# A change to a kernel

A Trainium2 kernel in raw Bass. Each change is traced through the code before it is run; then its result is given, and at the end why.

## The inputs

From the reference program:

~~~python
D_MODEL = 1024
BATCH = 1
SEQ = 512
DEPTH = 2
HEAD_DIM = 64
SWA_HEADS = 6
SWA_WIDTH = SWA_HEADS * HEAD_DIM
DILATED_BRANCHES = ((128, 1), (512, 4), (2048, 16))
SWA_BLOCK = 128
S5_CHANNELS = 256
S5_GROUP = 16
S5_GROUPS = S5_CHANNELS // S5_GROUP
S5_STATE = 64
S5_DT_MIN = 1e-3
S5_DT_MAX = 1e-1
MLA_HEADS = 6
MLA_NOPE = 64
MLA_ROPE = 32
MLA_QK = MLA_NOPE + MLA_ROPE
MLA_V = 64
MLA_WIDTH = MLA_HEADS * MLA_V
MLA_Q_LORA = 256
MLA_KV_LORA = 128
ROPE_THETA = 10000.0
ATTN_BLOCK = 128
D_MIX = SWA_WIDTH + S5_CHANNELS + MLA_WIDTH
IN_SPLITS = (SWA_WIDTH, SWA_WIDTH, SWA_WIDTH, S5_CHANNELS, MLA_Q_LORA, MLA_KV_LORA, MLA_ROPE)
IN_COLS = 3 * SWA_WIDTH + S5_CHANNELS + MLA_Q_LORA + MLA_KV_LORA + MLA_ROPE
T5_BUCKETS = 32
T5_MAX_DISTANCE = 2048
PEER_KEYS = 128
PEER_EXPERTS = PEER_KEYS * PEER_KEYS
PEER_HEADS = 8
PEER_TOPK = 16
PEER_DKEY = 256
PEER_BLOCK = 128
EPS = 1e-6
kernel_name = "hybrid_swa_s5_mla_peer_trunk"
~~~

The reference program's inputs, by name, type and shape:

~~~text
x: float32 [1, 512, 1024]
c: float32 [1, 1024]
w_in: float32 [2, 1024, 1824]
w_out: float32 [2, 1024, 1024]
mix_gain: float32 [2, 1024]
norm1_gain: float32 [2, 1024]
norm2_gain: float32 [2, 1024]
w_ada: float32 [2, 1024, 6144]
b_ada: float32 [2, 6144]
rel_bias: float32 [6, 32]
swa_q_gain: float32 [2, 64]
swa_k_gain: float32 [2, 64]
mla_q_lora_gain: float32 [2, 256]
mla_kv_lora_gain: float32 [2, 128]
w_uq: float32 [2, 256, 576]
w_ukv: float32 [2, 128, 768]
mla_q_gain: float32 [2, 96]
mla_k_gain: float32 [2, 96]
s5_a_re: float32 [2, 16, 64]
s5_a_im: float32 [2, 16, 64]
s5_b_re: float32 [2, 16, 64, 16]
s5_b_im: float32 [2, 16, 64, 16]
s5_c_re: float32 [2, 16, 16, 64]
s5_c_im: float32 [2, 16, 16, 64]
s5_d: float32 [2, 256]
s5_log_dt: float32 [2, 16]
w_glu: float32 [2, 256, 256]
b_glu: float32 [2, 256]
peer_wq: float32 [2, 1024, 2048]
peer_subkeys: float32 [2, 8, 2, 128, 128]
peer_u: float32 [2, 16384, 1024]
peer_v: float32 [2, 16384, 1024]
~~~

## The kernel

This version passes the check below. Parts that the changes do not touch are left out, as marked.

~~~python
import math
from contextlib import ExitStack
import numpy as np
import concourse.bass as bass
from concourse import mybir
ALU = mybir.AluOpType
ACT = mybir.ActivationFunctionType
AX = mybir.AxisListType
F32 = mybir.dt.float32
I32 = mybir.dt.int32
U32 = mybir.dt.uint32
P = 128
D = 1024
KD = D // P
S = 512
T = S // P
DEPTH = 2
TILES = DEPTH * T
# ... lines 19 to 22 left out
GROUPS = 16
STATE = 64
GC = 16
SJ = GROUPS * STATE // P
# ... lines 27 to 31 left out
KVLORA = 128
KEYS = 128
EXPERTS = KEYS * KEYS
# ... lines 35 to 42 stand in the diff
EPS = 1e-6
BUCKETS = 32
MAXDIST = 2048
# ... lines 46 to 49 left out
GELU_S = math.sqrt(0.044715)
GELU_T = math.sqrt(2.0 / math.pi)
ROUND = 1.5 * 2.0 ** 23
# ... lines 53 to 71 stand in the diff
                  / np.float32(math.log(MAXDIST / 16)) * np.float32(16)).astype(np.int32)
    bucket = np.where(dist < 16, dist, np.minimum(large, BUCKETS - 1))
    mult = sum(((dist >= 0) & (dist % dil == 0) & (dist <= window)).astype(np.float32)
               for window, dil in BRANCHES)
    rows = np.zeros((BUCKETS + 2, TOEP), np.float32)
    for b in range(BUCKETS):
        rows[b] = (bucket == b) & (dist >= 0)
    rows[BUCKETS] = np.where(mult > 0, np.log(np.maximum(mult, 1)), NEG)
# ... lines 80 to 85 left out
    pack = np.zeros((P, CPW), np.float32)
    pack[:, CP_EYE:CP_EYE + P] = np.eye(P)
    pack[::32, CP_SEL:CP_SEL + P] = 1.0
    pack[:, CP_COS:CP_COS + T * HALFR] = np.cos(ang).astype(np.float32).reshape(T, P, HALFR).transpose(1, 0, 2).reshape(P, -1)
    pack[:, CP_SIN:CP_SIN + T * HALFR] = np.sin(ang).astype(np.float32).reshape(T, P, HALFR).transpose(1, 0, 2).reshape(P, -1)
    means = [1 / HD] * 12 + [1 / QLORA, 1 / KVLORA, 1 / ROPE] + [1 / NOPE] * 6 + [1 / ROPE] * 6 + [1 / NOPE] * 6 + \
# ... lines 92 to 98 stand in the diff
    }
class Link:
    def __init__(self, eng, own):
        self.eng, self.own, self.count = eng, own, {}
    def mark(self, ins, sem=None):
        sem = sem or self.own
        n = self.count[sem.name] = self.count.get(sem.name, 0) + 1
        ins.then_inc(sem, 1)
        return n
    def __call__(self, ins, sem=None):
        n = self.mark(ins, sem)
        self.eng.wait_ge(sem or self.own, n)
class Feed:
    def __init__(self, work):
        self.work = work
        self.due = next(work, None)
    def upto(self, step):
        while self.due is not None and self.due <= step:
            self.due = next(self.work, None)
ADA_IN = {0: (0, 1, 2, 4, 3), 1: (5,), T - 1: (0, 1), T: (2, 4, 3), T + 1: (5,)}
# ... lines 119 to 134 stand in the diff
    order = []
    for j in range(TILES):
        ada = [("ada", l, 4 * r + c) for l, r in ada_rows(j) for c in range(4)]
        wi = [("wi", j, i) for i in range(8)]
        if j == 0:
            order += ada[:8] + wi + ada[8:9] + [("glu", j, 0), ("uk", j, 0)] + ada[9:18]
        else:
            order += wi + ada + [("glu", j, 0), ("uk", j, 0)]
        order += [("wo", j, i) for i in range(4)] + (ada[18:] if j == 0 else []) + [("wq", j, i) for i in range(8)]
    return order
def build(nc, a, out):
    outer = ExitStack()
    with outer:
        def sem(name):
            return outer.enter_context(nc.semaphore(name))
        top = FLOOR
        def place(name, shape, dt=F32, offset=None):
            nonlocal top
            size = -(-4 * math.prod(shape[1:]) // 32) * 32
            if offset is None:
                offset = top
                top += size
            assert offset + size <= CEILING, (name, offset, size)
            return nc.alloc_sbuf_tensor_at(name, shape, dt, offset=offset)
        ringbuf = place("ringbuf", [P, RING, 2 * D])
        MOD = place("MOD", [P, 4, D])
# ... lines 161 to 163 left out
        HT = place("HT", [P, KD, P])
        KTS = place("KTS", [P, 3, S])
        KTM = place("KTM", [QK, HEADS, S])
        VS = place("VS", [P, T, SWA])
        VM = place("VM", [P, T, SWA])
        BW = place("BW", [P, 2, 2, P])
# ... lines 170 to 184 stand in the diff
        MODC = place("MODC", [P, 2, 2, KD])
        MAG = place("MAG", [P, DEPTH, SJ])
        CAR = place("CAR", [P, 2, SJ])
        V0 = place("V0", [P, 24])
        RS = place("RS", [P, 24])
        NT = place("NT", [P, 24])
        VN = place("VN", [P, 2])
        RN = place("RN", [P, 2])
# ... lines 193 to 200 stand in the diff
        base = top
        ZB = [place(f"ZB{i}", [P, 4, P], offset=base + 2048 * i) for i in range(7)]
        YT, SQ5, G5, YB = (place(s, [P, 2, P], offset=base + 1024 * i) for i, s in enumerate(("YT", "SQ5", "G5", "YB")))
        PB = place("PB", [P, 2, S], offset=base)
        PT = place("PT", [P, 2, S], offset=base + 4096)
        BM = place("BM", [P, 2, S], offset=base + 8192)
        QTS = place("QTS", [P, 3, P], offset=base + 12288)
        SQ = place("SQ", [P, D], offset=base + 14336)
        QTM = place("QTM", [QK, HEADS, P], offset=base + 14336)
        CT = place("CT", [P, 3, P], offset=base + 18432)
        QM = place("QM", [P, HEADS, QK], offset=base + 19968)
        KC = place("KC", [P, HEADS, QK], offset=base + 22272)
        UT = place("UT", [P, 2, P], offset=base + 24576)
        PRJ = place("PRJ", [P, 1184], offset=base + 25600)
        R7 = place("R7", [P, 7, ROPE], offset=base + 30336)
        HM = place("HM", [P, D], offset=base + 31232)
        KR = place("KR", [P, 1, ROPE], offset=base + 35328)
# ... lines 218 to 244 stand in the diff
        xmid = nc.dram_tensor("xmid", (TILES, P, D), F32, kind="Internal").ap()
        xend = nc.dram_tensor("xend", (T, P, D), F32, kind="Internal").ap()
        dve_step, act_step, route_step = sem("dve_step"), sem("act_step"), sem("route_step")
        consts, bias_in, lp_in, s5b_in, gb_in = (sem(s) for s in ("consts", "bias_in", "lp_in", "s5b_in", "gb_in"))
        rel_in, bias_rows, bias_copied, bias_stored, skew_in, exp_c, cbc_in = (
            sem(s) for s in ("rel_in", "bias_rows", "bias_copied", "bias_stored", "skew_in", "exp_c", "cbc_in"))
        w_in = [sem(f"w_in{b}") for b in range(2 + FIRST)]
        sk_in = [sem(f"sk_in{b}") for b in range(2)]
# ... lines 253 to 259 stand in the diff
        u_ev, bu_mm, rotated, prod, y_mm, s5_y, s5_sq, s5_z, s5_th, s5_g, s5_gate, s5_yb = (
            sem(f"s5_{s}") for s in ("u_ev", "bu_mm", "rotated", "prod", "y_mm", "y", "sq", "z", "th", "g", "gate", "yb"))
        yb_tp, yb_ev, wi_ev = sem("yb_tp"), sem("yb_ev"), sem("wi_ev")
        sq_c, sq_q, at_rs, cn, cq_tp, ct_ev, swa_n, swa_tp, swa_ev, sq3, v_ev, prep_used, mla_n, mla_tp, mla_ev = (
            sem(f"at_{s}") for s in ("sq_c", "sq_q", "rs", "cn", "cq_tp", "ct_ev", "swa_n", "swa_tp", "swa_ev", "sq3",
                                     "v_ev", "prep_used", "mla_n", "mla_tp", "mla_ev"))
        lg, lmax, pexp, ptp, pev, omm, at_fin = (sem(f"at_{s}") for s in ("lg", "lmax", "pexp", "ptp", "pev", "omm", "fin"))
        mx_ss, mx_rs, mx_n, mx_tp, mx_ev, wo_res = (sem(f"mx_{s}") for s in ("ss", "rs", "n", "tp", "ev", "res"))
        n2_ss, n2_h, n2_tp, n2_ev = (sem(f"n2_{s}") for s in ("ss", "h", "tp", "ev"))
        q_mm, q_ev, s_ev, s_mm = sem("q_mm"), sem("q_ev"), sem("s_ev"), sem("s_mm")
        g_in, g_exp, idx_done = sem("g_in"), sem("g_exp"), sem("idx_done")
        dotted, squared, gated, diag_in, summed = (sem(f"v_{s}") for s in ("dotted", "squared", "gated", "diag_in", "summed"))
        sides_a, sides_d, folded, x_done = (sem(f"f_{s}") for s in ("sides_a", "sides_d", "folded", "x_done"))
        order = chunk_order()
        number = {c: n for n, c in enumerate(order)}
        ada_number = {c: m for m, c in enumerate(x for x in order if x[0] == "ada")}
        first = number[("wi", 1, 0)]
        slot, turn, before, held = [], [], [], {}
# ... lines 278 to 285 left out
        def ada_done(l, r):
            return ada_number[("ada", l, 4 * r + 3)] + 1
        def sp_program(sp):
            stores = {"xm": 0, "xf": 0}
            def chunk(c):
                kind, j, i = c
                n = number[c]
                if before[n] is not None:
# ... lines 294 to 300 stand in the diff
                    src, w = a["p_glu"][l], 2 * S5C
                elif kind == "uk":
                    src, w = a["p_uk"][l], UKW
                else:
                    src, w = a[f"p_{kind}"][l, :, i * CHUNK:(i + 1) * CHUNK], CHUNK
                sp.dma_start(weights(n)[:, 0:w], src).then_inc(w_in[slot[n]], 16)
            def keys(j, i):
                m = PH * j + i
                if m >= 2:
                    sp.wait_ge(s_mm, m - 1)
                sp.dma_start(SKT[:, m % 2, :], a["p_sk"][j // T, :, i * WIDE:(i + 1) * WIDE]).then_inc(sk_in[m % 2], 16)
            def load_s5(l):
                sp.dma_start(S5P[:, :, :].rearrange("p i j -> p (i j)"), a["p_s5a"][l]).then_inc(s5b_in, 16)
# ... lines 314 to 325 left out
            sp.dma_start(ccol[:, 0, :], a["c"].rearrange("a (k p) -> p (a k)", p=P),
                         allow_slow_non_contiguous=True).then_inc(consts, 16)
            sp.dma_start(CPK[:, :], a["c_pack"]).then_inc(consts, 16)
            sp.dma_start(sel[BUCKETS:BUCKETS + 2, :], a["c_sel"][BUCKETS:BUCKETS + 2, :]).then_inc(rel_in, 16)
            sp.dma_start(sel[0:BUCKETS, HEADS:HEADS + 1], a["c_sel"][0:BUCKETS, HEADS:HEADS + 1],
                         allow_slow_non_contiguous=True).then_inc(rel_in, 16)
            sp.dma_start(sel[0:BUCKETS, 0:HEADS], a["rel_bias"].rearrange("h b -> b h"),
# ... lines 333 to 338 stand in the diff
            load_s5(0)
            for i in range(2, 6):
                chunk(order[i])
# ... lines 342 to 352 left out
            for j in range(TILES):
                l, t = divmod(j, T)
                mine = order[number[("wi", j, 0)]:number[("wo", j, 2)]]
                if j == 0:
                    mine = order[16:24]
# ... lines 358 to 408 left out
                if j + 1 < TILES:
                    sp.wait_ge(xm_out, 16 * (j + 1))
                    if j + 1 < T:
                        src = a["x"][0, (j + 1) * P:(j + 2) * P, :]
                    else:
                        sp.wait_ge(xf_out, 16 * (j + 2 - T))
                        src = xend[j + 1 - T]
                    sp.dma_start(XM[:, :], src).then_inc(xm_in, 16)
            store_f(TILES - 2)
            load_f(TILES - 1)
            store_f(TILES - 1)
            sp.wait_ge(xf_out, 16 * TILES)
        def pool_program(pool):
# ... lines 422 to 429 stand in the diff
                if n >= RING:
                    pool.wait_ge(summed, n - RING + 1)
                pool.indirect_dma_start(
                    out=ring[n % RING], out_offset=None, in_=table,
                    in_offset=bass.IndirectOffsetOnAxis(ap=IDX[:, k % 2, s:s + 1], axis=0)).then_inc(ring_in[n % RING], 16)
        def pe_program(pe):
            def ada(chunks, step, bank=4):
                def combine(c):
                    m, r = ada_number[c], c[2] // 4
                    pe.wait_ge(ad_ev, m + 1)
                    if m >= 1:
                        pe.wait_ge(ad_out, m)
                    if r < 2:
                        for h in range(2):
                            last = pe.matmul(PS[:, bank + 1, 2 * h:2 * h + 2], ADP[:, h * P:(h + 1) * P], SEL[:, 0:2],
                                             start=True, stop=True)
                    else:
                        last = pe.matmul(PS[:, bank + 1, 0:WIDE], SEL, ADP[:, :], start=True, stop=True)
                    last.then_inc(ad_mm, 1)
                for i, c in enumerate(chunks):
                    yield step + i // 2
                    n, m = number[c], ada_number[c]
# ... lines 452 to 462 stand in the diff
                for h in range(2):
                    for c in range(2):
                        last = pe.transpose(PS[:, 6 + h, c * P:(c + 1) * P],
                                            BBS[:, c, 4 * h:4 * h + 4, :].rearrange("p j g -> p (j g)"), eye)
                    last.then_inc(bw_tp, 1)
            def tile(j):
# ... lines 469 to 472 left out
                pe.wait_ge(q_ev, PH * j) if j else pe.wait_ge(ad_out, 8)
# ... lines 474 to 480 left out
                pe.wait_ge(n1_ev, KD * (j + 1))
# ... lines 482 to 486 left out
                last.then_inc(w_done, 1)
# ... lines 488 to 494 left out
                if j >= 1:
                    pe.wait_ge(s_ev, PH * j)
# ... lines 497 to 506 left out
                for i in range(1, 8):
# ... lines 508 to 517 left out
                    last.then_inc(w_done, 1)
# ... lines 519 to 536 left out
                if more:
                    pe.wait_ge(ad_out, ada_number[more[-1]] + 1)
# ... lines 539 to 556 left out
                last.then_inc(w_done, 1)
# ... lines 558 to 571 left out
                last.then_inc(w_done, 1)
# ... lines 573 to 641 left out
                for i in range(4):
# ... lines 643 to 645 left out
                    if i == 0:
                        pe.wait_ge(bw_ev, 2 * (l + 2 if j == T - 1 else l + 1))
                        pe.wait_ge(mx_ev, KD * (j + 1))
# ... lines 649 to 654 left out
                    last.then_inc(w_done, 1)
# ... lines 656 to 665 left out
                def score(i):
                    m = PH * j + i
                    pe.wait_ge(q_ev, m + 1)
# ... lines 669 to 673 left out
                    last.then_inc(s_mm, 1)
                for i in range(PH):
# ... lines 676 to 678 left out
                    pe.wait_ge(q_ev, m - 1) if i >= 2 else pe.wait_ge(n2_ev, 2 * (j + 1))
# ... lines 680 to 684 left out
                    last.then_inc(w_done, 1)
# ... lines 686 to 689 left out
            def background():
# ... lines 691 to 696 left out
                pe.wait_ge(cbc_in, 1)
# ... lines 698 to 700 left out
            def pair(k, i):
# ... lines 702 to 707 left out
                for c in range(2):
                    for q in range(2):
                        row = ring[(n + q) % RING]
# ... lines 711 to 718 left out
            def fold_sides(k):
                pe.wait_ge(sides_a, k + 1)
                pe.wait_ge(sides_d, k + 1)
                pe.wait_ge(s_ev, PH * min(k + 2, TILES))
# ... lines 723 to 736 left out
            fold_sides(TILES - 1)
        def act_program(act):
            link = Link(act, act_step)
            def ada_ev(chunks, step, bank=4):
# ... lines 741 to 747 stand in the diff
                    if r == 4:
                        continue
                    act.wait_ge(ad_mm, m + 1)
                    if r < 2:
                        act.activation(MODC[:, l, r, 2 * at_:2 * at_ + 2], PS[:, bank + 1, 0:4:2], ACT.Copy).then_inc(ad_out, 1)
                    else:
                        act.activation(MOD[:, (2, 4, 3, 5).index(r), at_ * WIDE:(at_ + 1) * WIDE], PS[:, bank + 1, 0:WIDE],
                                       ACT.Copy).then_inc(ad_out, 1)
            def setup(l):
                dt, tmp, w, sn, s2 = (K5[:, i, :] for i in range(5))
                act.wait_ge(s5b_in, 64 * (l + 1))
                act.activation(dt, S5P[:, 2, :], ACT.Exp).then_inc(k_act, 1)
# ... lines 760 to 766 left out
                act.wait_ge(tab_f, l + 1)
                link(act.activation(CS[:, :, :], SN[:, :, :], ACT.Sin, scale=TWO_PI / 2))
                act.activation(SN[:, :, :], SN[:, :, :], ACT.Sin, scale=TWO_PI).then_inc(tab, 1)
# ... lines 770 to 777 stand in the diff
                    act.wait_ge(bw_tp, 2 * l + h + 1)
                    act.activation(BW[:, :, h, :], PS[:, 6 + h, 0:2 * P], ACT.Copy).then_inc(bw_ev, 1)
            def head(j, step):
                l = j // T
                if step == 0:
# ... lines 783 to 786 left out
                elif step == 1:
                    act.wait_ge(n1_rs, j + 1)
                    act.activation(HM[:, :], XM[:, :], ACT.Copy, scale=RN[:, 0:1]).then_inc(n1_h, 1)
                elif step == 2:
                    if j:
                        act.wait_ge(w_done, number[("wq", j - 1, 7)] + 1)
                    act.wait_ge(modc, l + 1)
# ... lines 794 to 798 left out
                elif step == 3:
                    act.wait_ge(w_done, number[("wi", j, 0)] + 1)
                    if j >= 2:
                        act.wait_ge(folded, j - 1)
                    act.activation(UT[:, :, :].rearrange("p h n -> p (h n)"), PS[:, 4, 0:WIDE], ACT.Copy).then_inc(u_ev, 1)
            def tile(j):
# ... lines 805 to 822 stand in the diff
                    bw_evac(0)
                    side = ada_ev([("ada", 0, 4 * r + c) for r in (2, 4, 3) for c in range(4)], 0, 0)
                    next(side)
                for i in range(1, 8):
                    yield at(j, 6 + i)
                    w = PIECES[i][1]
                    act.wait_ge(w_done, number[("wi", j, i)] + 1)
# ... lines 830 to 837 left out
                    act.activation(dst, PS[:, 4 + i % 2, 0:w], ACT.Copy).then_inc(wi_ev, 1)
# ... lines 839 to 859 left out
                for c, lo, hi in ((12, 768, 1024), (13, 1024, 1152)):
                    act.activation(PRJ[:, lo:hi], PRJ[:, lo:hi], ACT.Copy, scale=RS[:, c:c + 1]).then_inc(cn, 1)
# ... lines 862 to 873 left out
                act.wait_ge(w_done, number[("glu", j, 0)] + 1)
# ... lines 875 to 879 left out
                act.wait_ge(w_done, number[("uk", j, 0)] + 1)
                act.activation(VM[:, t, :], PS[:, 7, 0:384], ACT.Copy).then_inc(v_ev, 1)
                for bank, lo, w in ((4, 0, 384), (5, 384, 192), (6, 576, 384)):
                    act.activation(SQ[:, lo:lo + w], PS[:, bank, 0:w], ACT.Square).then_inc(sq3, 1)
                yield at(j, 17)
                act.wait_ge(yb_tp, j + 1)
                act.activation(HM[:, SWA:SWA + S5C], PS[:, 7, 0:WIDE], ACT.Copy, scale=0.25).then_inc(yb_ev, 1)
# ... lines 887 to 900 left out
                def evac(i):
# ... lines 902 to 905 left out
                    act.activation(PT[:, i % 2, 0:width], PS[:, 6, 0:width], ACT.Copy).then_inc(pev, 1)
# ... lines 907 to 925 left out
                for c, lo, hi in ((0, 0, SWA), (1, SWA, SWA + S5C), (2, SWA + S5C, D)):
                    act.activation(HM[:, lo:hi], HM[:, lo:hi], ACT.Copy, scale=RS[:, c:c + 1]).then_inc(mx_n, 1)
# ... lines 928 to 944 left out
                for b in range(2):
                    act.wait_ge(n2_tp, 2 * j + b + 1)
                    act.activation(HT[:, 4 * b:4 * b + 4, :].rearrange("p k n -> p (k n)"), PS[:, 4 + b, :],
                                   ACT.Copy).then_inc(n2_ev, 1)
                def score_ev(i):
# ... lines 950 to 970 stand in the diff
                next(first8)
                head(0, 0)
# ... lines 973 to 976 left out
                next(tables0)
                for _ in range(5):
# ... lines 979 to 989 stand in the diff
                for q in range(2):
                    th = link.mark(act.activation(TH[:, b, q:q + 1], SQY[:, b, q:q + 1], ACT.Tanh,
                                                  scale=Y[:, b, q:q + 1], bias=Y[:, b, q:q + 1]))
                act.wait_ge(gated, m + 1)
                act.wait_ge(act_step, th)
                for q in range(2):
                    w = link.mark(act.activation(W[:, b, q:q + 1], TH[:, b, q:q + 1], ACT.Identity,
# ... lines 997 to 1004 left out
            def sides(k):
                act.wait_ge(summed, SLOTS * (k + 1))
                act.activation(SIDES[:, 0, :, :], PS[:, 0:2, :], ACT.Copy).then_inc(sides_a, 1)
# ... lines 1008 to 1010 left out
            for k in range(TILES):
                feed.upto(PHASE[k] - 1)
                for i in range(PAIRS):
                    pair(k, i)
                    if k > 0 and i == 0:
                        sides(k - 1)
                    feed.upto(PHASE[k] + i)
# ... lines 1018 to 1024 stand in the diff
                link(dve.tensor_scalar(y.bitcast(I32), t.bitcast(I32), -1.0, float(0x5F3759DF), ALU.mult, ALU.add))
                for i in range(3):
                    link(dve.tensor_tensor(t, y, y, ALU.mult))
                    link(dve.scalar_tensor_tensor(t, t, -0.5, v, ALU.mult, ALU.mult))
                    last = dve.scalar_tensor_tensor(y, t, 1.5, y, ALU.add, ALU.mult)
                    if i < 2:
# ... lines 1031 to 1044 stand in the diff
                    dve.tensor_scalar(wr[:, half * 320:half * 320 + 320], PS[0:HEADS + 1, 2 + half, 0:320], -1.0, None,
                                      ALU.mult).then_inc(bias_copied, 1)
                norm1(0)
                for _ in setup(0):
                    pass
            def ada(chunks, step, bank=4):
                for i, c in enumerate(chunks):
                    m, l, r, at_ = ada_number[c], c[1], c[2] // 4, c[2] % 4
                    if r == 4:
                        yield step + i // 2
                        row = MOD[:, 1, at_ * WIDE:(at_ + 1) * WIDE]
                        dve.wait_ge(gb_in, 16 * (l + 1))
                        dve.wait_ge(ad_mm, m + 1)
# ... lines 1058 to 1060 left out
                    if (r, at_) == (1, 3):
                        yield step + i // 2
                        dve.wait_ge(ad_out, m + 1)
                        dve.scalar_tensor_tensor(MODC[:, l, 1, :], MODC[:, l, 1, :], 1.0, G1C[:, l, :],
                                                 ALU.add, ALU.mult).then_inc(modc, 1)
# ... lines 1066 to 1130 left out
            def tile(j):
# ... lines 1132 to 1200 left out
                dve.tensor_tensor(x, x, RS[:, 0:12].unsqueeze(2).to_broadcast([P, 12, HD]), ALU.mult).then_inc(swa_n, 1)
# ... lines 1202 to 1238 left out
                dve.tensor_copy(KC[:, :, NOPE:QK], KR[:, :, :].to_broadcast([P, HEADS, ROPE])).then_inc(mla_n, 1)
# ... lines 1240 to 1275 left out
                for i in range(4):
                    yield at(j, 36 + i)
                    cols = slice(i * WIDE, (i + 1) * WIDE)
                    dve.wait_ge(w_done, number[("wo", j, i)] + 1)
                    if i == 0:
                        dve.wait_ge(ad_out, ada_done(l, 2))
# ... lines 1282 to 1290 left out
                dve.wait_ge(ad_out, ada_done(l, 3))
                dve.wait_ge(wo_res, 4 * (j + 1))
                link(dve.scalar_tensor_tensor(h2, XM[:, :], RN[:, 1:2], MOD[:, 1, :], ALU.mult, ALU.mult))
                dve.tensor_tensor(h2, h2, MOD[:, 2, :], ALU.add).then_inc(n2_h, 1)
                yield from route(j)
# ... lines 1296 to 1302 stand in the diff
                    ins.then_inc(route_step, 1)
                early = j + 1 < TILES
                def next_norm():
                    nonlocal early
                    if early and now >= at(j + 1, 1):
                        early = False
                        norm1(j + 1)
                def top16(values, tops, places):
                    for half in range(2):
                        part = slice(8 * half, 8 * half + 8)
                        step(dve.max(tops[:, part], values))
                        dve.wait_ge(route_step, routed)
                        step(dve.max_index(places[:, part], tops[:, part], values))
                        if half == 0:
# ... lines 1317 to 1369 stand in the diff
                    for side in range(2):
                        top16(SC[:, 2 * h + side, :], T1[:, 2 * h + side, :], I1[:, 2 * h + side, :])
                        now += 0.65
                        yield now
                        next_norm()
                    dve.wait_ge(route_step, routed)
                    step(dve.tensor_tensor(CA[:, :, :], T1[:, 2 * h, :].unsqueeze(2).to_broadcast([P, TOPK, TOPK]),
# ... lines 1377 to 1387 stand in the diff
                    next_norm()
            def background():
                yield at(0, 0)
                once()
                yield from ada([("ada", 0, i) for i in range(8)], at(0, 0))
                for j in range(TILES):
# ... lines 1394 to 1400 stand in the diff
                    row = ring[n % RING][:, 0:D]
                    dve.scalar_tensor_tensor(row, row, GELU_T, H2[:, k % 2, :], ALU.mult, ALU.mult,
                                             accum_out=Y[:, b, q:q + 1]).then_inc(dotted, 1)
                dve.wait_ge(dotted, 2 * m + 2)
                dve.tensor_tensor(G[:, b, :], Y[:, b, :], GATE[:, k % 2, 2 * i:2 * i + 2], ALU.mult).then_inc(gated, 1)
            def sides(k):
                dve.wait_ge(summed, SLOTS * (k + 1))
                dve.tensor_copy(SIDES[:, 1, :, :], PS[:, 2:4, :]).then_inc(sides_d, 1)
            def finish(k):
                dve.wait_ge(folded, k + 1)
                dve.wait_ge(xf_in, 16 * (k + 1))
                dve.wait_ge(ad_out, ada_done(k // T, 5))
# ... lines 1413 to 1444 left out
                dve_program(dve)
def kernel(**inputs):
    import numpy as _np
# ... lines 1448 to 1454 stand in the diff
    wi = v["w_in"]
    laid = {"x": v["x"], "c": v["c"], "rel_bias": v["rel_bias"], "norm2_gain": v["norm2_gain"]}
    laid["p_wi"] = _np.concatenate([rows(wi[:, :, lo:lo + w], w) for lo, w in PIECES], axis=2)
    laid["p_wo"] = _np.concatenate([rows(v["w_out"][:, :, i * WIDE:(i + 1) * WIDE], WIDE) for i in range(4)], axis=2)
    laid["p_wq"] = _np.concatenate([rows(v["peer_wq"][:, :, i * WIDE:(i + 1) * WIDE], WIDE) for i in range(8)], axis=2)
    laid["p_sk"] = v["peer_subkeys"].transpose(0, 4, 1, 2, 3).reshape(DEPTH, P, PH * 2 * KEYS)
    uq = v["w_uq"].reshape(DEPTH, QLORA, HEADS, QK)
    uq = _np.concatenate([uq[:, :, :, :NOPE].reshape(DEPTH, QLORA, -1), uq[:, :, :, NOPE:].reshape(DEPTH, QLORA, -1)], axis=2)
# ... lines 1463 to 1472 stand in the diff
    none = _np.zeros((DEPTH, P - QK), _np.float32)
    def state(w):
        return w.reshape(DEPTH, SJ, 2, STATE, -1).transpose(0, 2, 3, 1, 4).reshape(DEPTH, P, SJ, -1)
    gq, gk = v["mla_q_gain"], v["mla_k_gain"]
    rope = _np.concatenate([_np.tile(gq[:, NOPE:], (1, HEADS)), gk[:, NOPE:]], axis=1)
    ldt = _np.broadcast_to(v["s5_log_dt"][:, :, None], (DEPTH, GROUPS, STATE))
    laid["p_s5a"] = _np.concatenate([state(v["s5_a_re"])[:, :, :, 0], state(v["s5_a_im"])[:, :, :, 0],
                                     state(ldt)[:, :, :, 0]], axis=2)
    laid["p_g1"] = v["norm1_gain"].reshape(DEPTH * KD, P).T
    laid["p_lp"] = _np.concatenate([
        cols(v["mix_gain"], 8),
        _np.tile(v["swa_q_gain"], (1, 2))[:, :, None], _np.tile(v["swa_k_gain"], (1, 2))[:, :, None],
# ... lines 1485 to 1495 left out
    laid["p_s5c"] = _np.concatenate([blocks(v["s5_c_re"].transpose(0, 1, 3, 2)), blocks(v["s5_c_im"].transpose(0, 1, 3, 2))],
                                    axis=2)
# ... lines 1498 to 1508 left out
~~~

## The check

Each version is built for the chip and then run in the instruction-level simulator with its race detector on. The run must end, and the outputs must be finite and agree with the reference within bounds. A version can fail by a data race, a semaphore race, a deadlock, NaN or inf, wrong values, a read of memory that it has not written, or a refusal by the build. The simulator fills memory that was never written with NaN and refuses most reads of bytes that still belong to an earlier tile.

## Change 1, to the kernel above

~~~diff
--- before.py
+++ after.py
@@ -35,8 +35,11 @@
 PH = 8
 TOPK = 16
 SLOTS = PH * TOPK
+BATCH = 2
+BATCHES = PH // BATCH
+LOT = SLOTS // BATCHES
 PAIRS = SLOTS // 2
-RING = 8
+RING = 10
 FIRST = 4
 DIAGS = 4
 HALF = P // 2
@@ -53,19 +56,20 @@
 ROUND13 = 1.5 * 2.0 ** 10
 TWO_PI = 6.283185
 TOEP = 640
-FLOOR = 16512
+SCRATCH = 2048
+FLOOR = SCRATCH + 128
 CEILING = 229344
 WIDE = 256
 CHUNK = KD * WIDE
-ADA_W = CHUNK + WIDE
+ADA_ROWS = DEPTH * 24
 PIECES = ((768 + 384, 256), (768 + 640, 256), (768 + 896, 160), (0, 256), (256, 256), (512, 256), (768, 192), (960, 192))
 WI_AT = [sum(KD * w for _, w in PIECES[:i]) for i in range(len(PIECES) + 1)]
 UKW = 2 * HEADS * QK + HEADS * (NOPE + HD)
 LP_MIX, LP_SQ, LP_SK, LP_MQ, LP_MK, LP_QL, LP_KV, LP_D, LP_BG, LP_ROPE = (
     0, 8, 9, 10, 11, 12, 14, 15, 17, 19)
 LPW = LP_ROPE + 7 * ROPE
-CP_EYE, CP_SEL, CP_COS, CP_SIN, CP_MEANS, CP_LIST, CP_E0 = 0, 128, 256, 320, 384, 424, 440
-CPW = 441
+CP_EYE, CP_SEL, CP_COS, CP_SIN, CP_MEANS, CP_LIST = 0, 128, 256, 320, 384, 424
+CPW = 440
 def constants():
     dist = S - 1 - np.arange(TOEP)
     large = 16 + (np.log(np.maximum(dist, 1).astype(np.float32) / np.float32(16))
@@ -92,7 +96,6 @@
         [1 / SWA, 1 / S5C, 1 / SWA]
     pack[:, CP_MEANS:CP_MEANS + len(means)] = np.array(means, np.float32)
     pack[:, CP_LIST:CP_LIST + TOPK] = np.arange(TOPK)
-    pack[0, CP_E0] = 1.0
     return {
         "c_rows": rows, "c_sel": sel, "c_pack": pack,
         "c_steps": np.broadcast_to(np.arange(1, P + 1, dtype=np.float32), (P, P)).copy(),
@@ -119,16 +122,27 @@
 def shift(j):
     return 2 * len(ADA_IN.get(j, ())) if j > 0 else 0
 def clocks():
-    start, phase = [-PAIRS], [0]
+    start, phase = [-LEAD], [0]
     for j in range(1, TILES + 1):
         start.append(max(phase[j - 1], start[j - 1] + shift(j - 1) + TAIL - 3))
         phase.append(max(phase[j - 1] + PAIRS, start[j] + shift(j) + READY) if j < TILES else None)
     return start, phase
-READY = 56
+LEAD = 58
+READY = 54
 TAIL = 65
 START, PHASE = clocks()
 def at(j, step):
     return START[j] + step + (shift(j) if step >= 14 else 0)
+def route_clock(j):
+    heads, batches, now = [], [], at(j, 43)
+    for h in range(PH):
+        now = max(now, at(j, 43.5 + 1.5 * h))
+        heads.append(now)
+        now += 2.0
+        if h % BATCH == BATCH - 1:
+            batches.append(now)
+            now += 1.4
+    return heads, batches
 def ada_rows(j):
     return [(0 if j < T - 1 else 1, r) for r in ADA_IN.get(j, ())]
 def chunk_order():
@@ -170,15 +184,16 @@
         CW = place("CW", [P, 2, SJ, 32])
         SN = place("SN", [P, SJ, P])
         CS = place("CS", [P, SJ, P])
-        WB = place("WB", [P, 2, ADA_W])
+        WB = place("WB", [P, 2, CHUNK])
         SKT = place("SKT", [P, 2, 2 * P])
         DIAG = place("DIAG", [P, DIAGS, HALF])
         fold = place("fold", [P, HALF])
         CPK = place("CPK", [P, CPW])
-        CBC = place("CBC", [P, KD + 1, 32])
+        CBC = place("CBC", [P, KD, 32])
         LP = place("LP", [P, LPW])
         LQ = place("LQ", [P, 4])
         ADP = place("ADP", [P, WIDE])
+        ADB = place("ADB", [ADA_ROWS, WIDE])
         IDX = place("IDX", [P, 2, SLOTS], U32)
         GATE = place("GATE", [P, 2, SLOTS])
         G1C = place("G1C", [P, DEPTH, KD])
@@ -193,8 +208,8 @@
         NMX = place("NMX", [P, 4])
         DEN = place("DEN", [P, 2 * HEADS])
         RDN = place("RDN", [P, 2 * HEADS])
-        Y, SQY, TH, G, W = (place(f"v_{s}", [P, 4, 2]) for s in ("y", "sq", "th", "g", "w"))
-        SU = place("SU", [P, PH // 2])
+        Y, SQY, TH, G, W = (place(f"v_{s}", [P, RING // 2, 2]) for s in ("y", "sq", "th", "g", "w"))
+        SU = place("SU", [P, BATCH])
         eye = CPK[:, CP_EYE:CP_EYE + P]
         SEL = CPK[:, CP_SEL:CP_SEL + P]
         ring = [ringbuf[:, b, :] for b in range(RING)]
@@ -218,27 +233,27 @@
         BRI = place("BRI", [P, 2, SJ, 32], offset=base + 18432)
         BBS = place("BBS", [P, 2, SJ, 32], offset=base + 20480)
         BT = place("BT", [P, SJ, 32], offset=base + 22528)
-        S5P = place("S5P", [P, 3, SJ], offset=base + 36608)
+        S5P = place("S5P", [P, 3, SJ], offset=base + 36416)
         STP = place("STP", [P, P], offset=base + 35456)
-        K5 = place("K5", [P, 20, SJ], offset=base + 35968)
+        K5 = place("K5", [P, 14, SJ], offset=base + 35968)
         SC = place("SC", [P, 2 * PH, KEYS], offset=base)
         T1 = place("T1", [P, 2 * PH, TOPK], offset=base + 8192)
         I1 = place("I1", [P, 2 * PH, TOPK], U32, offset=base + 9216)
         I1f = place("I1f", [P, 2 * PH, TOPK], offset=base + 10240)
         B1 = place("B1", [P, PH, TOPK], offset=base + 11264)
         BC = place("BC", [P, PH, TOPK], U32, offset=base + 11776)
-        EQ = place("EQ", [P, SLOTS // 2, TOPK], offset=base + 12288)
+        EQ = place("EQ", [P, LOT, TOPK], offset=base + 12288)
         CA = place("CA", [P, TOPK, TOPK], offset=base + 16384)
-        B2 = place("B2", [P, 2, SLOTS // 2], U32, offset=base + 17408)
-        B2f = place("B2f", [P, 2, SLOTS // 2], offset=base + 17920)
-        EX = place("EX", [P, 2, SLOTS // 2], offset=base + 18432)
+        B2 = place("B2", [P, 2, LOT], U32, offset=base + 17408)
+        B2f = place("B2f", [P, 2, LOT], offset=base + 17920)
+        EX = place("EX", [P, 2, LOT], offset=base + 18432)
         QP = place("QP", [P, 2, WIDE], offset=base + 18944)
         SIDES = place("SIDES", [P, 2, 2, S], offset=base + 18944)
         rows = nc.alloc_sbuf_tensor_at("rows", [BUCKETS + 2, TOEP], F32, offset=FLOOR + 0)
         sel = nc.alloc_sbuf_tensor_at("sel", [BUCKETS + 2, HEADS + 1], F32, offset=FLOOR + 2560)
         wr = nc.alloc_sbuf_tensor_at("wr", [HEADS + 1, TOEP], F32, offset=FLOOR + 3136)
         ccol = nc.alloc_sbuf_tensor_at("ccol", [P, 3, KD], F32, offset=FLOOR + 5696)
-        WF = nc.alloc_sbuf_tensor_at("WF", [P, FIRST, ADA_W], F32, offset=FLOOR + 24576)
+        WF = nc.alloc_sbuf_tensor_at("WF", [P, FIRST, CHUNK], F32, offset=FLOOR + 24576)
         PS = outer.enter_context(nc.psum_tensor("PS", [P, 8, 512], F32))
         toep = nc.dram_tensor("toep", (HEADS + 1, TOEP), F32, kind="Internal").ap()
         skew = nc.dram_tensor("skew", (HEADS + 1, P, TOEP + 1), F32, kind="Internal").ap()
@@ -253,7 +268,7 @@
         bm_in = [sem(f"bm_in{b}") for b in range(2)]
         ring_in = [sem(f"ring_in{b}") for b in range(RING)]
         w_done = sem("w_done")
-        ad_ev, ad_mm, ad_out, modc = sem("ad_ev"), sem("ad_mm"), sem("ad_out"), sem("modc")
+        ad_dot, ad_ev, ad_mm, ad_out, modc = (sem(s) for s in ("ad_dot", "ad_ev", "ad_mm", "ad_out", "modc"))
         k_act, k_dve, bw_tp, bw_ev, tab_f, tab = (sem(f"s5_{s}") for s in ("k_act", "k_dve", "bw_tp", "bw_ev", "tab_f", "tab"))
         xm_in, xm_out, xf_in, xf_out = (sem(s) for s in ("xm_in", "xm_out", "xf_in", "xf_out"))
         n1_ss, n1_rs, n1_h, n1_tp, n1_ev = (sem(f"n1_{s}") for s in ("ss", "rs", "h", "tp", "ev"))
@@ -294,7 +309,7 @@
                     sp.wait_ge(w_done, before[n] + 1)
                 l = j // T
                 if kind == "ada":
-                    src, w = a["p_ada"][j, :, i * ADA_W:(i + 1) * ADA_W], ADA_W
+                    src, w = a["p_ada"][j, :, i * CHUNK:(i + 1) * CHUNK], CHUNK
                 elif kind == "wi":
                     src, w = a["p_wi"][l, :, WI_AT[i]:WI_AT[i + 1]], WI_AT[i + 1] - WI_AT[i]
                 elif kind == "glu":
@@ -333,6 +348,7 @@
                          allow_slow_non_contiguous=True).then_inc(rel_in, 16)
             sp.dma_start(rows[:, :], a["c_rows"]).then_inc(bias_in, 16)
             sp.dma_start(G1C[:, :, :].rearrange("p l k -> p (l k)"), a["p_g1"]).then_inc(consts, 16)
+            sp.dma_start(ADB[:, :], a["p_bada"]).then_inc(consts, 16)
             chunk(order[0])
             chunk(order[1])
             sp.dma_start(XM[:, :], a["x"][0, 0:P, :]).then_inc(xm_in, 16)
@@ -422,8 +438,8 @@
             table = a["p_uv"]
             for n in range(TILES * SLOTS):
                 k, s = divmod(n, SLOTS)
-                if s % (SLOTS // 2) == 0:
-                    pool.wait_ge(idx_done, 2 * k + 1 + s // (SLOTS // 2))
+                if s % LOT == 0:
+                    pool.wait_ge(idx_done, BATCHES * k + 1 + s // LOT)
                 if n == 0:
                     pool.wait_ge(w_done, first)
                     pool.wait_ge(bias_stored, 16)
@@ -452,11 +468,14 @@
                     pe.wait_ge(w_in[slot[n]], turn[n])
                     if i >= 1:
                         pe.wait_ge(ad_ev, m)
-                    for k in range(KD + 1):
+                    row = 24 * c[1] + c[2]
+                    for k in range(KD):
                         g = 32 * (k % 4)
                         last = pe.matmul(PS[g:g + 32, bank, 0:WIDE], CBC[:, k, :], weights(n)[:, k * WIDE:(k + 1) * WIDE],
-                                         start=(k < 4), stop=(k >= 5), skip_group_check=True)
+                                         start=(k < 4), stop=(5 <= k), skip_group_check=True)
                     last.then_inc(w_done, 1)
+                    pe.matmul(PS[0:32, bank, 0:WIDE], eye[0:ADA_ROWS, row:row + 1].to_broadcast([ADA_ROWS, 32]),
+                              ADB[:, :], start=False, stop=True, skip_group_check=True).then_inc(ad_dot, 1)
                     combine(c)
             def setup(l):
                 pe.wait_ge(k_dve, 3 * (l + 1))
@@ -741,7 +760,7 @@
                 for i, c in enumerate(chunks):
                     yield step + i // 2
                     m, l, r, at_ = ada_number[c], c[1], c[2] // 4, c[2] % 4
-                    act.wait_ge(w_done, number[c] + 1)
+                    act.wait_ge(ad_dot, m + 1)
                     if m >= 1:
                         act.wait_ge(ad_mm, m)
                     act.activation(ADP[:, :], PS[:, bank, 0:WIDE], ACT.Copy).then_inc(ad_ev, 1)
@@ -770,8 +789,8 @@
                 link(act.activation(CS[:, :, :], CS[:, :, :], ACT.Square, scale=math.sqrt(2.0)))
                 act.activation(CS[:, :, :], CS[:, :, :], ACT.Copy, scale=-1.0, bias=1.0).then_inc(tab, 1)
             def gates(j, g):
-                act.wait_ge(g_in, 2 * j + g + 1)
-                gate = GATE[:, j % 2, g * SLOTS // 2:(g + 1) * SLOTS // 2]
+                act.wait_ge(g_in, BATCHES * j + g + 1)
+                gate = GATE[:, j % 2, g * LOT:(g + 1) * LOT]
                 act.activation(gate, gate, ACT.Exp).then_inc(g_exp, 1)
             def bw_evac(l):
                 for h in range(2):
@@ -805,18 +824,19 @@
                 l, t = divmod(j, T)
                 kcols = slice(t * P, (t + 1) * P)
                 owed = j > 0
+                last = route_clock(j - 1)[1][-1] + 0.5 if j else None
                 for step in range(2 if j == 0 else 0, 4):
-                    if owed and at(j - 1, TAIL - 1) <= at(j, step):
+                    if owed and last <= at(j, step):
                         owed = False
-                        yield at(j - 1, TAIL - 1)
-                        gates(j - 1, 1)
+                        yield last
+                        gates(j - 1, BATCHES - 1)
                     yield at(j, step)
                     if j == 0 and step == 3:
                         next(tables0, None)
                     head(j, step)
                 if owed:
-                    yield at(j - 1, TAIL - 1)
-                    gates(j - 1, 1)
+                    yield last
+                    gates(j - 1, BATCHES - 1)
                 side = None
                 if j == 0:
                     yield at(j, 4)
@@ -950,21 +970,26 @@
                     act.wait_ge(s_mm, PH * j + i + 1)
                     act.activation(SC[:, 2 * i:2 * i + 2, :].rearrange("p h n -> p (h n)"), PS[:, 6 + i % 2, 0:WIDE],
                                    ACT.Copy).then_inc(s_ev, 1)
-                for i in range(PH):
+                due = [(b + 0.5, g) for g, b in enumerate(route_clock(j)[1][:-1])]
+                for i in range(PH + 1):
+                    while due and due[0][0] <= at(j, 42 + 1.5 * i):
+                        b, g = due.pop(0)
+                        yield b
+                        gates(j, g)
                     yield at(j, 42 + 1.5 * i)
-                    act.wait_ge(w_done, number[("wq", j, i)] + 1)
-                    if i >= 2:
-                        act.wait_ge(s_mm, PH * j + i - 1)
-                    act.activation(QP[:, i % 2, :], PS[:, 4 + i % 2, 0:WIDE], ACT.Copy).then_inc(q_ev, 1)
+                    if i < PH:
+                        act.wait_ge(w_done, number[("wq", j, i)] + 1)
+                        if i >= 2:
+                            act.wait_ge(s_mm, PH * j + i - 1)
+                        act.activation(QP[:, i % 2, :], PS[:, 4 + i % 2, 0:WIDE], ACT.Copy).then_inc(q_ev, 1)
                     if i >= 1:
                         score_ev(i - 1)
-                yield at(j, 42 + 1.5 * PH)
-                score_ev(PH - 1)
-                yield at(j, READY - 3)
-                gates(j, 0)
+                for b, g in due:
+                    yield b
+                    gates(j, g)
             def background():
                 yield at(0, 0)
-                act.wait_ge(consts, 48)
+                act.wait_ge(consts, 64)
                 act.activation(ccol[:, 1, :], ccol[:, 0, :], ACT.Exp, scale=-1.0).then_inc(exp_c, 1)
                 first8 = ada_ev([("ada", 0, i) for i in range(8)], at(0, 0))
                 next(first8)
@@ -979,11 +1004,11 @@
                     next(first8, None)
                 for j in range(TILES):
                     yield from tile(j)
-                yield at(TILES - 1, TAIL - 1)
-                gates(TILES - 1, 1)
+                yield route_clock(TILES - 1)[1][-1] + 0.5
+                gates(TILES - 1, BATCHES - 1)
             def pair(k, i):
                 m = PAIRS * k + i
-                b = m % 4
+                b = m % (RING // 2)
                 act.wait_ge(dotted, 2 * m + 2)
                 act.activation(SQY[:, b, :], Y[:, b, :], ACT.Square, scale=GELU_S / GELU_T).then_inc(squared, 1)
                 act.wait_ge(squared, m + 1)
@@ -1018,7 +1043,7 @@
             sides(TILES - 1)
         def dve_program(dve):
             link = Link(dve, dve_step)
-            routed = 0
+            routed = batched = 0
             def rsqrt(v, y, n):
                 t = NT[:, 0:n]
                 link(dve.tensor_scalar(t.bitcast(I32), v.bitcast(I32), 1, None, ALU.logical_shift_right))
@@ -1031,14 +1056,12 @@
                         link(last)
                 return last
             def once():
-                dve.wait_ge(consts, 48)
+                dve.wait_ge(consts, 64)
                 dve.wait_ge(exp_c, 1)
                 link(dve.tensor_scalar(ccol[:, 1, :], ccol[:, 1, :], 1.0, None, ALU.add))
                 link(dve.reciprocal(ccol[:, 2, :], ccol[:, 1, :]))
                 link(dve.tensor_tensor(ccol[:, 0, :], ccol[:, 0, :], ccol[:, 2, :], ALU.mult))
-                link(dve.tensor_copy(CBC[:, 0:KD, :], ccol[:, 0, :].unsqueeze(2).to_broadcast([P, KD, 32])))
-                dve.tensor_copy(CBC[:, KD, :], CPK[:, CP_E0:CP_E0 + 1].to_broadcast([P, 32])).then_inc(cbc_in, 1)
-                dve.wait_ge(cbc_in, 1)
+                dve.tensor_copy(CBC[:, :, :], ccol[:, 0, :].unsqueeze(2).to_broadcast([P, KD, 32])).then_inc(cbc_in, 1)
                 link(dve.tensor_tensor(fold[:, :], eye[:, 0:HALF], eye[:, HALF:P], ALU.add))
                 for half in range(2):
                     dve.wait_ge(bias_rows, half + 1)
@@ -1296,7 +1319,8 @@
             def route(j):
                 nonlocal routed
                 l = j // T
-                now = at(j, 43)
+                heads, batches = route_clock(j)
+                now = heads[0]
                 def step(ins):
                     nonlocal routed
                     routed += 1
@@ -1317,53 +1341,50 @@
                             dve.wait_ge(route_step, routed)
                             step(dve.match_replace(values, tops[:, part], values, LOWEST))
                             dve.wait_ge(route_step, routed)
-                def group(g):
-                    nonlocal now
-                    heads = slice(4 * g, 4 * g + 4)
-                    gate = GATE[:, j % 2, g * SLOTS // 2:(g + 1) * SLOTS // 2].rearrange("p (h s) -> p h s", s=TOPK)
+                def batch(g):
+                    nonlocal now, batched
+                    mine = slice(BATCH * g, BATCH * (g + 1))
+                    gate = GATE[:, j % 2, g * LOT:(g + 1) * LOT].rearrange("p (h s) -> p h s", s=TOPK)
                     dve.wait_ge(route_step, routed)
-                    dve.tensor_tensor(gate, B1[:, heads, :], B1[:, heads, 0:1].to_broadcast([P, 4, TOPK]),
+                    dve.tensor_tensor(gate, B1[:, mine, :], B1[:, mine, 0:1].to_broadcast([P, BATCH, TOPK]),
                                       ALU.subtract).then_inc(g_in, 1)
-                    bc = BC[:, heads, :].rearrange("p h s -> p (h s)")
-                    step(dve.tensor_copy(I1f[:, 8 * g:8 * g + 8, :], I1[:, 8 * g:8 * g + 8, :]))
+                    bc = BC[:, mine, :].rearrange("p h s -> p (h s)")
+                    both = slice(2 * BATCH * g, 2 * BATCH * (g + 1))
+                    step(dve.tensor_copy(I1f[:, both, :], I1[:, both, :]))
                     step(dve.tensor_scalar(B2[:, 0, :], bc, 4, None, ALU.logical_shift_right))
                     step(dve.tensor_scalar(B2[:, 1, :], bc, 15, None, ALU.bitwise_and))
                     dve.wait_ge(route_step, routed)
                     step(dve.tensor_copy(B2f[:, :, :], B2[:, :, :]))
-                    yield now
-                    next_norm()
-                    i4 = I1f[:, 8 * g:8 * g + 8, :].rearrange("p (h j) k -> p h j k", j=2)
-                    eq4 = EQ[:, :, :].rearrange("p (h s) k -> p h s k", h=4)
+                    i4 = I1f[:, both, :].rearrange("p (h j) k -> p h j k", j=2)
+                    eq4 = EQ[:, :, :].rearrange("p (h s) k -> p h s k", h=BATCH)
                     lst = CPK[:, CP_LIST:CP_LIST + TOPK]
                     for i in range(2):
-                        now += 1.3
+                        now += 0.7
                         yield now
                         next_norm()
                         dve.wait_ge(route_step, routed)
-                        step(dve.tensor_tensor(EQ[:, :, :], B2f[:, i, :].unsqueeze(2).to_broadcast([P, SLOTS // 2, TOPK]),
-                                               lst.unsqueeze(1).to_broadcast([P, SLOTS // 2, TOPK]), ALU.is_equal))
+                        step(dve.tensor_tensor(EQ[:, :, :], B2f[:, i, :].unsqueeze(2).to_broadcast([P, LOT, TOPK]),
+                                               lst.unsqueeze(1).to_broadcast([P, LOT, TOPK]), ALU.is_equal))
                         dve.wait_ge(route_step, routed)
-                        step(dve.tensor_tensor(eq4, eq4, i4[:, :, i, :].unsqueeze(2).to_broadcast([P, 4, TOPK, TOPK]),
+                        step(dve.tensor_tensor(eq4, eq4, i4[:, :, i, :].unsqueeze(2).to_broadcast([P, BATCH, TOPK, TOPK]),
                                                ALU.mult))
                         dve.wait_ge(route_step, routed)
                         step(dve.tensor_reduce(EX[:, i, :], EQ[:, :, :], AX.X, ALU.add))
                     dve.wait_ge(route_step, routed)
                     step(dve.scalar_tensor_tensor(EX[:, 0, :], EX[:, 0, :], float(KEYS), EX[:, 1, :], ALU.mult, ALU.add))
                     dve.wait_ge(route_step, routed)
-                    dve.tensor_scalar(IDX[:, j % 2, g * SLOTS // 2:(g + 1) * SLOTS // 2], EX[:, 0, :],
-                                      float(l * EXPERTS), None, ALU.add).then_inc(idx_done, 1)
-                    now = max(now, at(j, READY - 2 if g == 0 else TAIL))
-                    yield now
-                    next_norm()
-                    dve.wait_ge(g_exp, 2 * j + g + 1)
+                    dve.tensor_scalar(IDX[:, j % 2, g * LOT:(g + 1) * LOT], EX[:, 0, :], float(l * EXPERTS), None,
+                                      ALU.add).then_inc(idx_done, 1)
+                    dve.wait_ge(g_exp, BATCHES * j + g + 1)
                     step(dve.tensor_reduce(SU[:, :], gate, AX.X, ALU.add))
                     dve.wait_ge(route_step, routed)
                     step(dve.reciprocal(SU[:, :], SU[:, :]))
                     dve.wait_ge(route_step, routed)
                     step(dve.scalar_tensor_tensor(gate, gate, 0.5 / GELU_T,
-                                                  SU[:, :].unsqueeze(2).to_broadcast([P, 4, TOPK]), ALU.mult, ALU.mult))
+                                                  SU[:, :].unsqueeze(2).to_broadcast([P, BATCH, TOPK]), ALU.mult, ALU.mult))
+                    batched += 1
                 for h in range(PH):
-                    now = max(now, at(j, 43.5 + 1.5 * h))
+                    now = heads[h]
                     yield now
                     next_norm()
                     dve.wait_ge(s_ev, PH * j + h + 1)
@@ -1377,11 +1398,11 @@
                                            T1[:, 2 * h + 1, :].unsqueeze(1).to_broadcast([P, TOPK, TOPK]), ALU.add))
                     dve.wait_ge(route_step, routed)
                     top16(CA[:, :, :].rearrange("p a b -> p (a b)"), B1[:, h, :], BC[:, h, :])
-                    now += 0.7
-                    if h == 3:
-                        yield from group(0)
-                    if h == PH - 1:
-                        yield from group(1)
+                    if h % BATCH == BATCH - 1:
+                        now = batches[h // BATCH]
+                        yield now
+                        next_norm()
+                        yield from batch(h // BATCH)
                 if early:
                     now = max(now, at(j + 1, 1))
                     yield now
@@ -1394,7 +1415,8 @@
                     yield from tile(j)
             def pair(k, i):
                 m = PAIRS * k + i
-                b = m % 4
+                b = m % (RING // 2)
+                assert batched > (2 * m + 1) // LOT
                 for q in range(2):
                     n = 2 * m + q
                     dve.wait_ge(ring_in[n % RING], 16 * (n // RING + 1))
@@ -1448,7 +1470,7 @@
     import concourse.bacc as _bacc
     from concourse import mybir as _mybir
     from concourse.bass_utils import run_bass_kernel_spmd as _run
-    nc = _bacc.Bacc("TRN2", target_bir_lowering=False, num_devices=1)
+    nc = _bacc.Bacc("TRN2", target_bir_lowering=False, num_devices=1, dynamic_dma_scratch_size=SCRATCH)
     v = {n: _np.asarray(x) for n, x in inputs.items()}
     def rows(w, cols):
         return _np.asarray(w).reshape(DEPTH, -1, P, cols).transpose(0, 2, 1, 3).reshape(DEPTH, P, -1)
@@ -1463,10 +1485,8 @@
     ukv = v["w_ukv"].reshape(DEPTH, KVLORA, HEADS, 2, NOPE).transpose(0, 1, 3, 2, 4).reshape(DEPTH, KVLORA, -1)
     laid["p_uk"] = _np.concatenate([rows(uq, HEADS * QK), ukv], axis=2)
     laid["p_glu"] = rows(v["w_glu"], S5C)
-    ada = [_np.concatenate([rows(v["w_ada"][:, :, i * WIDE:(i + 1) * WIDE], WIDE),
-                            _np.broadcast_to(v["b_ada"][:, None, i * WIDE:(i + 1) * WIDE], (DEPTH, P, WIDE))], axis=2)
-           for i in range(24)]
-    laid["p_ada"] = _np.concatenate(ada, axis=2)
+    laid["p_ada"] = _np.concatenate([rows(v["w_ada"][:, :, i * WIDE:(i + 1) * WIDE], WIDE) for i in range(24)], axis=2)
+    laid["p_bada"] = v["b_ada"].reshape(ADA_ROWS, WIDE)
     def cols(w, n):
         return w.reshape(DEPTH, n, P).transpose(0, 2, 1)
     one = _np.ones((DEPTH, ROPE), _np.float32)
~~~

### Trace

1. Hunks in order.
 - Constants: BATCH=2, BATCHES=4, LOT=32, RING 8→10.
 - FLOOR 16512→2176, ADA_W dropped, ADA_ROWS=48, CP_E0 dropped.
 - Clocks: LEAD=58, READY 56→54, new `route_clock`.
 - Buffers: WB, WF and CBC shrink, ADB is new, `v_*` rings hold 5, SU holds 2, K5 goes 20→14, S5P moves to base+36416, EQ/B2/B2f/EX take LOT.
 - Semaphores: `ad_dot` is new, ring_in has 10.
 - SP: smaller ada chunk, ADB load on `consts`.
 - Pool: `idx_done` counted per batch.
 - PE: bias matmul from ADB.
 - ACT: waits `ad_dot`, four `gates` per tile, score loop and `due` list.
 - DVE: `once`, `batch`, pair index and assert.
 - Host: scratch 2048, `p_ada` without bias, `p_bada`.

2. Bias matmul. Chunk `("ada", l, i)` uses row 24l+i, and `b_ada` reshaped to (48, 256) has that row. k=0 starts quadrant 0, k=4 adds, and the bias matmul adds with `start=False`; the start flags of k=1..3 clear only quadrants 1..3, since the Trainium skill's PSUM page gives the zero region as bank × written quadrants. `SEL` sums rows 0, 32, 64 and 96, so the bias enters once. Operands are fp32 in SBUF, K=48, M=32, N=256, output one bank: legal.

3. Who fills ADB and CPK before PE reads? `consts` gets ccol, CPK, G1C and ADB, 4×16=64; DVE waits 64 before `cbc_in`, and PE has `pe.wait_ge(cbc_in, 1)`. ACT reads the bank after `ad_dot` m+1, incremented by the bias matmul itself. The dropped `dve.wait_ge(cbc_in, 1)` guarded nothing that the following `fold` op reads.

4. Space. The change is ringbuf +16384, FLOOR −14336, WB −2048, CBC −128, CPK −32, ADB +1024, five `v_*` +160: +1024 before `base`. The overlay's highest end falls from 36704 to 36512, so +832 in all. Lines 161 to 163 are left out; if they hold 16384 bytes (XM, two H2 halves, XF), base is 192768 and the end 229280 against 229344. K5 now ends at 35968+448=36416, where S5P begins. Whether left-out setup lines index K5 beyond 13 is not visible.

5. Ring and `v_*` slots. n=10 reuses slot 0 after `summed` ≥ 1; pair m reuses b=m%5, last used by pair m−5, elements n−10 of both q. DVE waits `ring_in` for both before writing G, so reuse stays ordered at m=5, in the middle and at m=511. WF lies in ring slots 3 to 6, and the first gather waits `w_done, first`. The scratch size's sufficiency is not settled by the Trainium skill.

6. Route clock relative to the tile, past its shift: heads 43.5, 45.5, 48.9, 50.9, 54.3, 56.3, 59.7, 61.7; batches 47.5, 52.9, 58.3, 63.7, each ending 1.4 later. Pair 16 needs batch 1 (ends 54.3), pair 48 needs batch 3 (65.1); PHASE is at least relative 54, so the assert holds. Counters: `g_in`, `g_exp`, `idx_done` each rise four times per tile, matching 4j+g+1.

7. Could ACT and DVE block each other at `g_exp`? ACT's gates stand at batch+0.5, DVE's wait at batch+1.4. Gates 0 falls at 48.0, after score_ev(1) at 45; gates 3 at 64.2, after the next tile's steps 0 to 2, while `next_norm` runs on DVE by 63.7. No cycle shows.

8. In `batch`, SU, EQ and B2 are rewritten only after `dve.wait_ge(route_step, routed)` at the start, which covers the previous batch's last step.

9. READY=54 moves the pairs earlier against the scores. START by hand, with shifts 0,2,0,4,6,2,0,0: −58, 4, 68, 130, 196, 264, 328, 390. PHASE: 0, 64, 128, 192, then tile 4 max(256, 196+6+54)=256, tile 5 max(320, 264+2+54)=320, then 384, 448.
 ACT runs `feed.upto(PHASE[k] - 1)`, `pair(k, 0)`, `sides(k - 1)`, and only then `feed.upto(PHASE[k] + i)`. The last score evacuation, `score_ev(7)`, yields at 42+1.5·8 = relative 54. For tile 4 that is 196+6+54=256, greater than 255; so it is issued after `sides(3)`. With READY=56, PHASE−1 was at least relative 55 and it came before.

10. Does that order matter? QP is base+18944..20992. SIDES has the same start, and ACT's `SIDES[:, 0, :, :]` covers base+18944..23040, all of QP. Score 7 on PE reads the QP half that ACT wrote at relative 52.5 (254.5, `QP[:, 1, :]`, base+19968..20992). ACT learns that score 7 has finished only through `act.wait_ge(s_mm, PH * j + i + 1)` in `score_ev(7)`; at i=7 it had waited only for s_mm up to score 6. So `sides(3)` overwrites QP with no wait on score 7's read.

11. Does another wait order it? `sides(3)` waits `summed` ≥ 512, met by PE's pair (3,63). PE's score 7 needs q_ev 40, produced by ACT at 254.5, after ACT's own pair (3,63) at 192+63=255. PE's yields for the scores are left out; a score placed after 255 on PE's clock follows pair (3,63) in its queue, so `summed` says nothing of it. `pair(4, 0)` on ACT waits `dotted` and `gated`; DVE by 255 has consumed heads 0 to 3 and batch 0, so it has waited s_ev only up to head 3. The gather for n=512 waits `summed` 503 and `idx_done`. None covers score 7.

12. PE's `pe.wait_ge(s_ev, PH * min(k + 2, TILES))` in `fold_sides(3)` delays the fold's read, not ACT's write. Tile 5 repeats the fault: relative 54 is 320 against upto(319). Tiles 1, 2, 3, 6 and 7 place it at 60, 122, 188, 382 and 444, before PHASE−1, so they are safe.

13. Weighing. The bias path, batch counters and ring reuse hold; K5's unseen indices and the scratch size stay open but show no fault. The earliest visible fault is at tile 4: ACT's SIDES write and PE's read of QP share bytes with no ordering. The unseen part is PE's exact slot for score 7. Wrong scores could follow, but the race detector should meet the unordered pair first. The forecast is a data race.

Verdict before the run: it fails with a data race (chance of passing: 14 in 100).

### Result

The version failed with a data race.

~~~text
RaceCondition: Single-core race (core 0)
WRITE(SIDES_136) without proper synchronization with prior op READ(QP_135) which is PE instruction #4615, but this WRITE is only synchronized with PE instructions through #4613.
Prior Instruction I-10797 :  PE Matmult out=[dt.float32@PS_set+3712:[[4096, 128], [1, 128]]] in=[dt.float32@SKT_64_set+384:[[512, 128], [1, 128]], dt.float32@QP_135_set+384:[[512, 128], [1, 128]]] start_tensor_calc=True stop_tensor_calc=True tile_size=(128, 128) tile_position=(0, 0)  update:S[s_mm]++1
Current Instruction I-19755 : ACT Activation wait:S[v_summed]>=512 out=[dt.float32@SIDES_136_set:[[2048, 128], [1, 1024]]] in=[dt.float32@PS_set:[[4096, 128], [1, 1024]], 0, 1, 0] func=ActivationFunctionType.Copy  update:S[f_sides_a]++1
~~~

## Trying a fix

Steps 9 to 11 found this: the WRITE is `sides(3)` on ACT (I-19755, `v_summed` ≥ 512), the READ score 7 on PE (#4615, covered only through #4613). The repair can supply `s_mm` in ACT's `sides`, which keeps READY at 54 and also serves tile 5.

~~~diff
--- before.py
+++ after.py
@@ -1030,4 +1030,5 @@
             def sides(k):
                 act.wait_ge(summed, SLOTS * (k + 1))
+                act.wait_ge(s_mm, PH * min(k + 2, TILES))
                 act.activation(SIDES[:, 0, :, :], PS[:, 0:2, :], ACT.Copy).then_inc(sides_a, 1)
             tables0 = setup(0)
~~~

For `sides(3)` the count is 40, which only score 7 of tile 4 completes, so its read of QP precedes the write; the last call waits 64. ACT issued `q_ev` 40 earlier, and `fold_sides` already needs those scores, so a cycle is unlikely, though PE's slots are left out. Later increments come from PE in order. Remaining risk lies in tiles 4 to 7, where a second fault may have been hidden. Chance of passing: 86 in 100.

The patched version passed the check.

The run confirms that the added wait orders ACT's `SIDES` write after score 7; the patched version was not run on a chip. It cures the fault and keeps READY at 54. In tiles 4 and 5 ACT gives up the freedom to copy before that score ends; elsewhere `score_ev(7)` has already made the wait. DVE's half starts at base+23040, past `QP`, so it needs no such wait.

## Why change 1 failed

Bytes that another engine reads may be overwritten only after a wait that covers the last of those reads, directly or through other waits. `QP` and ACT's half of `SIDES` share 2048 bytes, and `summed` counts nothing that follows the pairs in PE's queue.

In the original kernel START[4] was 194 and PHASE[4] 256, so `score_ev(7)` came due at 254, before `sides`. Its `s_mm` wait protected the bytes only through that queue order.

A chip is exposed as well: the Trainium skill's architecture page calls unsynchronised access by independent engines a real hazard.

The trace in hindsight. Steps 9 to 11 decided it: 256 against 255, the shared bytes, and `summed` as the only guard.

Step 11 rested on left-out PE lines for where score 7 stands; the message settles that it is not covered. Step 4's doubt about K5 indices and step 5's about scratch size met no objection in the simulator, since the patched version keeps both and passed; for a chip the scratch size stays open.

Step 12's repeat at tile 5 keeps its clock numbers in the patched version, 320 against 319, but `sides(4)` now waits for `s_mm` ≥ 48, so the late place of `score_ev(7)` no longer matters there.

To carry over. When schedule constants move in a kernel whose buffers overlap by phase, recompute for every tile whether the last wait that frees the shared bytes still comes earlier in the writer's queue than the overwrite.
